# Fourier branch: half-spectrum channel transform with interleaved groups, and the matching constant tables and weight row order

A Trainium2 kernel in raw Bass, reviewed for correctness before it was run.

## The reference

~~~python
import jax, jax.numpy as jnp
from jax import lax
import numpy as np
D_MODEL = 1024
BATCH = 1
SEQ = 256
DEPTH = 2
GRID_W = 64
CTX_LEN = 256
N_HEADS = 8
N_KV_HEADS = 2
HEAD_DIM = 64
GROUP = N_HEADS // N_KV_HEADS
WINDOW = 128
BLOCK = 128
ROPE_BASE = 10000.0
ROPE_FREQS = HEAD_DIM // 4
CONF_W = 256
CONF_K = 31
SC_W = 256
SC_K = 3
FN_W = 256
FN_GROUPS = 4
FN_GROUP_W = FN_W // FN_GROUPS
N_BRANCH = 4
Q_W = N_HEADS * HEAD_DIM
KV_W = N_KV_HEADS * HEAD_DIM
IN_SIZES = (Q_W, KV_W, KV_W, 2 * CONF_W, SC_W, SC_W, SC_W, FN_W, N_BRANCH * D_MODEL)
IN_W = Q_W + 2 * KV_W + 2 * CONF_W + 3 * SC_W + FN_W + N_BRANCH * D_MODEL
D_FF = 2816
FFN_K = 3
EPS = 1e-6
NEG_INF = -1e30
kernel_name = "hybrid_parallel_mixer_dit_block"
def split_cols(p, sizes):
    idx = []
    acc = 0
    for n in sizes[:-1]:
        acc += n
        idx.append(acc)
    return jnp.split(p, idx, axis=-1)
def rms_norm(x, g):
    xf = x.astype(jnp.float32)
    y = xf * lax.rsqrt(jnp.mean(xf * xf, axis=-1, keepdims=True) + EPS)
    return (y * g.astype(jnp.float32)).astype(x.dtype)
def layer_norm(x, g, b):
    xf = x.astype(jnp.float32)
    mu = jnp.mean(xf, axis=-1, keepdims=True)
    xc = xf - mu
    var = jnp.mean(xc * xc, axis=-1, keepdims=True)
    y = xc * lax.rsqrt(var + EPS) * g.astype(jnp.float32) + b.astype(jnp.float32)
    return y.astype(x.dtype)
def adaln(cvec, w, b):
    m = jax.nn.silu(cvec) @ w + b
    return [t[..., None, :] for t in jnp.split(m, 6, axis=-1)]
def modulate(h, shift, scale):
    return h * (1 + scale) + shift
def dwconv(x, w, b=None):
    k, ch = w.shape
    pad = (k - 1) // 2
    y = lax.conv_general_dilated(
        x, w[:, None, :].astype(x.dtype), window_strides=(1,), padding=[(pad, pad)],
        dimension_numbers=("NWC", "WIO", "NWC"), feature_group_count=ch)
    if b is not None:
        y = y + b.astype(x.dtype)
    return y
def axial_rope_tables(n_tokens):
    rows = n_tokens // GRID_W
    r = jnp.repeat(jnp.arange(rows), GRID_W)
    col = jnp.tile(jnp.arange(GRID_W), rows)
    inv = ROPE_BASE ** (-jnp.arange(ROPE_FREQS, dtype=jnp.float32) / ROPE_FREQS)
    ang = jnp.stack([r, col], axis=-1).astype(jnp.float32)[:, :, None] * inv
    return jnp.cos(ang)[:, None, :, None, :], jnp.sin(ang)[:, None, :, None, :]
def apply_rope(x, cos, sin):
    b, s, h, _ = x.shape
    xs = x.astype(jnp.float32).reshape(b, s, h, 2, 2, ROPE_FREQS)
    rot = jnp.stack([-xs[..., 1, :], xs[..., 0, :]], axis=-2)
    return (xs * cos + rot * sin).reshape(b, s, h, HEAD_DIM).astype(x.dtype)
def attend_with_sink(q, k, v, sink, mask):
    s = jnp.einsum("bqhgd,bkhd->bhgqk", q, k, preferred_element_type=jnp.float32) * (HEAD_DIM ** -0.5)
    if mask is not None:
        s = jnp.where(mask, s, NEG_INF)
    sk = sink.astype(jnp.float32)[None, :, :, None, None]
    m = jnp.maximum(jnp.max(s, axis=-1, keepdims=True), sk)
    p = jnp.exp(s - m)
    denom = jnp.sum(p, axis=-1, keepdims=True) + jnp.exp(sk - m)
    return jnp.einsum("bhgqk,bkhd->bqhgd", (p / denom).astype(v.dtype), v)
def windowed_latent_attention(q, k, v, kc, vc, sink):
    b, s = q.shape[:2]
    nb = s // BLOCK
    band = BLOCK + 2 * WINDOW
    def bands(t):
        tp = jnp.pad(t, ((0, 0), (WINDOW, WINDOW), (0, 0), (0, 0)))
        tb = tp.reshape(b, nb + 2, BLOCK, N_KV_HEADS, HEAD_DIM)
        tb = jnp.concatenate([tb[:, :-2], tb[:, 1:-1], tb[:, 2:]], axis=2)
        return jnp.moveaxis(tb, 1, 0)
    qb = jnp.moveaxis(q.reshape(b, nb, BLOCK, N_KV_HEADS, GROUP, HEAD_DIM), 1, 0)
    rel = jnp.arange(band)[None, :] - WINDOW - jnp.arange(BLOCK)[:, None]
    in_win = jnp.abs(rel) <= WINDOW
    kpos = jnp.arange(nb)[:, None] * BLOCK - WINDOW + jnp.arange(band)[None, :]
    valid = in_win[None] & ((kpos >= 0) & (kpos < s))[:, None, :]
    ctx_ok = jnp.ones((BLOCK, kc.shape[1]), dtype=bool)
    def one_block(args):
        qi, ki, vi, mi = args
        kk = jnp.concatenate([ki, kc], axis=1)
        vv = jnp.concatenate([vi, vc], axis=1)
        mm = jnp.concatenate([mi, ctx_ok], axis=1)
        return attend_with_sink(qi, kk, vv, sink, mm)
    out = lax.map(one_block, (qb, bands(k), bands(v), valid))
    return jnp.moveaxis(out, 0, 1).reshape(b, s, Q_W)
def local_branches(p_conf, p_b, p_c, p_x, p_fn, conf_dw_w, conf_dw_b, conf_ln_g, conf_ln_b, sc_w):
    a, g = jnp.split(p_conf, 2, axis=-1)
    u = dwconv(a * jax.nn.sigmoid(g), conf_dw_w, conf_dw_b)
    y_conf = jax.nn.silu(layer_norm(u, conf_ln_g, conf_ln_b))
    y_sc = p_b * dwconv(p_c * p_x, sc_w)
    bsz, n = p_fn.shape[:2]
    f = p_fn.astype(jnp.float32).reshape(bsz, n, FN_GROUPS, FN_GROUP_W)
    y_fn = jnp.fft.fft2(f, axes=(1, 3), norm="ortho").real.astype(p_fn.dtype).reshape(bsz, n, FN_W)
    return y_conf, y_sc, y_fn
def merge_branches(ys, p_gate, w_brs, w_out):
    gates = jnp.split(jax.nn.sigmoid(p_gate), N_BRANCH, axis=-1)
    m = gates[0] * (ys[0] @ w_brs[0])
    for g, y, w in zip(gates[1:], ys[1:], w_brs[1:]):
        m = m + g * (y @ w)
    return m @ w_out
def mixer_output(p, y_attn, conf_dw_w, conf_dw_b, conf_ln_g, conf_ln_b, sc_w, w_brs, w_out):
    y_conf, y_sc, y_fn = local_branches(p[3], p[4], p[5], p[6], p[7],
                                        conf_dw_w, conf_dw_b, conf_ln_g, conf_ln_b, sc_w)
    return merge_branches((y_attn, y_conf, y_sc, y_fn), p[8], w_brs, w_out)
def conv_ffn(h, w_up, dw_w, dw_b, w_down):
    a, b = jnp.split(h @ w_up, 2, axis=-1)
    return (jax.nn.silu(dwconv(a, dw_w, dw_b)) * b) @ w_down
def setup_inputs(seed: int = 0) -> dict:
    key = jax.random.key(seed)
    ks = jax.random.split(key, 25)
    D = D_MODEL
    def nrm(k, shape, s):
        return jax.random.normal(k, shape, jnp.float32) * s
    return {
        "x": nrm(ks[0], (BATCH, SEQ, D), 1.0),
        "c": nrm(ks[1], (BATCH, D), 1.0),
        "ctx": nrm(ks[2], (BATCH, CTX_LEN, D), 1.0),
        "c_ctx": nrm(ks[3], (D,), 1.0),
        "w_ada": nrm(ks[4], (DEPTH, D, 6 * D), 0.5 * D ** -0.5),
        "b_ada": nrm(ks[5], (DEPTH, 6 * D), 0.02),
        "g_mix": 1.0 + nrm(ks[6], (DEPTH, D), 0.02),
        "w_in": nrm(ks[7], (DEPTH, D, IN_W), D ** -0.5),
        "attn_sink": nrm(ks[8], (DEPTH, N_HEADS), 1.0),
        "conf_dw_w": nrm(ks[9], (DEPTH, CONF_K, CONF_W), CONF_K ** -0.5),
        "conf_dw_b": nrm(ks[10], (DEPTH, CONF_W), 0.02),
        "conf_ln_g": 1.0 + nrm(ks[11], (DEPTH, CONF_W), 0.02),
        "conf_ln_b": nrm(ks[12], (DEPTH, CONF_W), 0.02),
        "sc_w": nrm(ks[13], (DEPTH, SC_K, SC_W), SC_K ** -0.5),
        "w_br_attn": nrm(ks[14], (DEPTH, Q_W, D), Q_W ** -0.5),
        "w_br_conf": nrm(ks[15], (DEPTH, CONF_W, D), CONF_W ** -0.5),
        "w_br_sconv": nrm(ks[16], (DEPTH, SC_W, D), SC_W ** -0.5),
        "w_br_fourier": nrm(ks[17], (DEPTH, FN_W, D), FN_W ** -0.5),
        "w_out": nrm(ks[18], (DEPTH, D, D), D ** -0.5),
        "g_ffn": 1.0 + nrm(ks[19], (DEPTH, D), 0.02),
        "w_up": nrm(ks[20], (DEPTH, D, 2 * D_FF), D ** -0.5),
        "ffn_dw_w": nrm(ks[21], (DEPTH, FFN_K, D_FF), FFN_K ** -0.5),
        "ffn_dw_b": nrm(ks[22], (DEPTH, D_FF), 0.02),
        "w_down": nrm(ks[23], (DEPTH, D_FF, D), D_FF ** -0.5),
        "g_final": 1.0 + nrm(ks[24], (D,), 0.02),
    }
def reference(x, c, ctx, c_ctx, w_ada, b_ada, g_mix, w_in, attn_sink, conf_dw_w, conf_dw_b,
              conf_ln_g, conf_ln_b, sc_w, w_br_attn, w_br_conf, w_br_sconv, w_br_fourier, w_out,
              g_ffn, w_up, ffn_dw_w, ffn_dw_b, w_down, g_final):
    b, s = x.shape[:2]
    lc = ctx.shape[1]
    cos, sin = axial_rope_tables(s)
    for l in range(DEPTH):
        last = l == DEPTH - 1
        sh1, sc1, gt1, sh2, sc2, gt2 = adaln(c, w_ada[l], b_ada[l])
        csh1, csc1, cgt1, csh2, csc2, cgt2 = adaln(c_ctx, w_ada[l], b_ada[l])
        sink = attn_sink[l].reshape(N_KV_HEADS, GROUP)
        w_brs = (w_br_attn[l], w_br_conf[l], w_br_sconv[l], w_br_fourier[l])
        hx = modulate(rms_norm(x, g_mix[l]), sh1, sc1)
        hc = modulate(rms_norm(ctx, g_mix[l]), csh1, csc1)
        px = split_cols(hx @ w_in[l], IN_SIZES)
        q = apply_rope(px[0].reshape(b, s, N_HEADS, HEAD_DIM), cos, sin)
        k = apply_rope(px[1].reshape(b, s, N_KV_HEADS, HEAD_DIM), cos, sin)
        v = px[2].reshape(b, s, N_KV_HEADS, HEAD_DIM)
        if last:
            kc, vc = jnp.split(hc @ w_in[l][:, Q_W:Q_W + 2 * KV_W], 2, axis=-1)
        else:
            pc = split_cols(hc @ w_in[l], IN_SIZES)
            kc, vc = pc[1], pc[2]
        kc = kc.reshape(b, lc, N_KV_HEADS, HEAD_DIM)
        vc = vc.reshape(b, lc, N_KV_HEADS, HEAD_DIM)
        y_attn = windowed_latent_attention(q, k, v, kc, vc, sink)
        x = x + gt1 * mixer_output(px, y_attn, conf_dw_w[l], conf_dw_b[l], conf_ln_g[l],
                                   conf_ln_b[l], sc_w[l], w_brs, w_out[l])
        if not last:
            qc = pc[0].reshape(b, lc, N_KV_HEADS, GROUP, HEAD_DIM)
            yc_attn = attend_with_sink(qc, kc, vc, sink, None).reshape(b, lc, Q_W)
            ctx = ctx + cgt1 * mixer_output(pc, yc_attn, conf_dw_w[l], conf_dw_b[l], conf_ln_g[l],
                                            conf_ln_b[l], sc_w[l], w_brs, w_out[l])
        x = x + gt2 * conv_ffn(modulate(rms_norm(x, g_ffn[l]), sh2, sc2),
                               w_up[l], ffn_dw_w[l], ffn_dw_b[l], w_down[l])
        if not last:
            ctx = ctx + cgt2 * conv_ffn(modulate(rms_norm(ctx, g_ffn[l]), csh2, csc2),
                                        w_up[l], ffn_dw_w[l], ffn_dw_b[l], w_down[l])
    return rms_norm(x, g_final)
_drawn_inputs = setup_inputs
def setup_inputs(seed=0):
    import zlib
    import numpy as np
    out = dict(_drawn_inputs(seed))
    spreads = {}
    factors = {'ctx': 3.307,
     'g_mix': 4.827,
     'attn_sink': 8.0,
     'conf_dw_b': 64.0,
     'conf_ln_g': 200.0,
     'conf_ln_b': 200.0,
     'g_ffn': 20.199,
     'ffn_dw_b': 29.533,
     'g_final': 23.077}
    for name, (base, spread) in spreads.items():
        noise = np.random.default_rng([zlib.crc32(name.encode()), seed]).standard_normal(out[name].shape)
        drawn = base * np.exp(spread * noise) if base else spread * noise
        out[name] = __import__('jax').numpy.asarray(drawn.astype(out[name].dtype))
    for name, factor in factors.items():
        out[name] = (out[name] * factor).astype(out[name].dtype)
    return out
~~~

## The kernel before

This version passed the check below.

Parts that the change does not touch are left out, as marked.

~~~python
from contextlib import ExitStack
import concourse.bass as bass
from concourse import mybir
F32 = mybir.dt.float32
F32R = mybir.dt.float32r
BF16 = mybir.dt.bfloat16
ALU = mybir.AluOpType
ACT = mybir.ActivationFunctionType
AX = mybir.AxisListType
P = 128
D = 1024
DEPTH = 2
SEQ = 256
CTX = 256
KD = D // P
N_HEADS = 8
HEAD = 64
Q_W, KV_W = 512, 128
CONF_W, CONF_K = 256, 31
SC_W, SC_K = 256, 3
FN_W = 256
D_FF = 2816
HALF_FF = D_FF // 2 // P
EPS = 1e-6
NT = SEQ + CTX
PAD = (CONF_K - 1) // 2
SLOTS = 4
AHEAD = 3
TAPS = 2 * CONF_K
POOL_STEPS = 2 * CONF_K
ADA_A, ADA_B = 16, 32
ADA_L = ADA_A + ADA_B
PHASES = [("in", 18, 8), ("fn", 8, 10), ("sc", 8, 10), ("at", 12, 8), ("cf", 8, 10), ("out", 8, 8),
          ("up0", 22, 8), ("dn0", 8, HALF_FF), ("up1", 22, 8), ("dn1", 8, HALF_FF)]
START, SIZE, LEN = {}, [], {}
for _name, _count, _tiles in PHASES:
    START[_name] = len(SIZE)
    LEN[_name] = _count
    SIZE += [_tiles] * _count
PER_LAYER = len(SIZE)
TOTAL = DEPTH * PER_LAYER
ADA_START = {2: START["in"] + 1, 3: START["in"] + 9, 4: START["at"] + 5, 5: START["at"] + 13,
             8: START["up0"] + 2, 9: START["up0"] + 10, 6: START["dn0"],
             7: START["up1"], 10: START["up1"] + 8, 11: START["up1"] + 16}
ORDER = sorted(ADA_START, key=ADA_START.get)
FIRST_SLOTS = 6
FIRST_LEAD = AHEAD + 1
FIRST_LAG = [0, 0, 1, 2]
LAST_LATE, LAST_LAG = ("dn0", "dn1"), 3
POS = {_g: _p for _p, _g in enumerate(ORDER)}
REDUCE = {START["in"] + 16 if _g == 2 else ADA_START[_g] + 10 + (4 <= _g < 8) + (_g == 5): _g for _g in ADA_START}
ADA_END = {ADA_START[_g] + 8: _g for _g in ADA_START}
ADA_AT = {ADA_START[_g] + _k: 8 * _g + _k for _g in ADA_START for _k in range(8)}
assert len(ADA_AT) == DEPTH * ADA_L - ADA_A and max(REDUCE) < PER_LAYER - 1
ROPE_AT = [{5: 0, 6: 1, 7: 2, 8: 3, 15: 4}, {8: 0, 9: 1, 10: 2, 11: 3, 15: 4}]
SWAP_AT = [{8: 0, 9: 1, 10: 2, 11: 3, 18: 4}, {8: 0, 9: 1, 10: 2, 11: 3, 20: 4}]
FILLS = []
for _n in range(TOTAL):
    FILLS.append(("w", _n))
    if _n - AHEAD in ADA_AT:
        FILLS.append(("ada", ADA_AT[_n - AHEAD]))
PLACE = {_f: _p for _p, _f in enumerate(FILLS)}
def ada_vectors(a):
    return 2 if a < ADA_L or a % ADA_L < 16 else 1
ADA_STEPS, _s = {}, 0
for _kind, _a in FILLS:
    if _kind == "ada":
        _s += ada_vectors(_a)
        ADA_STEPS[_a] = _s
AT_ORDER = [(0, 0), (0, 1), (1, 0), (1, 1), (0, 2), (2, 0), (2, 1), (1, 2), (3, 0), (3, 1), (2, 2), (3, 2)]
VEC, _at = {}, 0
for _name, _n in [("cc", 2 * KD), ("b_ada", DEPTH * ADA_L), ("g_mix", DEPTH * KD), ("g_ffn", DEPTH * KD),
                  ("g_final", KD), ("sink", DEPTH * N_HEADS), ("conf_w", DEPTH * TAPS), ("conf_b", DEPTH * 2),
                  ("ln_g", DEPTH * 2), ("ln_b", DEPTH * 2), ("sc_w", DEPTH * 2 * SC_K),
                  ("ffn_w", DEPTH * 2 * HALF_FF * 3), ("ffn_b", DEPTH * 2 * HALF_FF), ("eps", 1), ("one", 1)]:
    VEC[_name] = _at
    _at += _n
NVEC = _at
MAT, _at = {}, 0
for _name, _n in [("ident", 128), ("mean", 128), ("fold", 32), ("chan", 256), ("pos", 512),
                  ("cos", 256), ("sin", 256)]:
    MAT[_name] = _at
    _at += _n
NMAT = _at
SQUARED = {1: 0, 2: 8, 3: 16, 4: 23}
SUMMED = {1: 0, 2: 7, 3: 14, 4: 20}
MEAN_IN, SPREAD_IN = 5, 10
def normed(r, s):
    return (2 * r if r < 4 else 7) + s + 1
class Step:
    def __init__(self, n, idx, i=None):
        self.n, self.idx, self.i = n, idx, i
        self.slot = n % SLOTS
    def up(self, base, per=4):
        return base if self.i is None else base + per * self.i
    def filled(self, item, ahead=0):
        p = PLACE[(item, self.n + ahead)]
        per = 0 if self.i is None else (PLACE[(item, self.n + ahead + SLOTS)] - p) * 16 // SLOTS
        return p % SLOTS, self.up(16 * (p // SLOTS + 1), per)
def walk(eng, layer, name, step, lead=0, skip=0, keep=0):
    first, count = layer * PER_LAYER + START[name], LEN[name]
    if lead:
        skip = max(skip, -(-lead // SLOTS))
    groups = (count - keep) // SLOTS
    if groups - skip < 2:
        skip = groups = 0
    for idx in range(lead, min(skip * SLOTS, count)):
        step(Step(first + idx, idx))
    if groups:
        with eng.Fori(skip, groups) as i:
            for j in range(SLOTS):
                step(Step(first + j, j, i))
        lead = 0
    for idx in range(max(lead, groups * SLOTS), count):
        step(Step(first + idx, idx))
def program(nc, io):
    ctx = ExitStack()
    with ctx:
# ... lines 119 to 129 left out
        SLOT = HALF_FF * P
# ... lines 131 to 135 left out
        X = place("X", [KD, NT])
# ... lines 137 to 196 left out
        psA = [ctx.enter_context(nc.psum_tensor(f"psA{b}", [P, 512], F32)) for b in range(4)]
        psB = [ctx.enter_context(nc.psum_tensor(f"psB{b}", [P, 512], F32)) for b in range(4)]
# ... lines 199 to 216 left out
        def sem(name):
            return ctx.enter_context(nc.semaphore(name))
# ... lines 219 to 238 left out
        swapped = [sem(f"swapped{j}") for j in range(5)]
        pads, rope, fc_mm, fc, fn_mm, fn_head, fn_rest = map(sem, (
            "pads", "rope", "fc_mm", "fc", "fn_mm", "fn_head", "fn_rest"))
        sc_step, sc_head, sc_rest, sigd = map(sem, ("sc_step", "sc_head", "sc_rest", "sigd"))
        s_mm, negm, expd, den, pn, t_mm, pt, o_mm, o_head, o_rest = map(sem, (
# ... lines 244 to 253 left out
        def V(name, i):
            return vec[:, VEC[name] + i:VEC[name] + i + 1]
        def Vd(name, i):
            return vec[:, bass.ds(VEC[name] + i, 1)]
        def streams(layer):
            return 2 if layer == 0 else 1
        def norm_streams(r):
            return 2 if r < 3 else 1
        def both(ap, T):
            return ap.rearrange("p (s t) -> p s t", s=T // SEQ)
        def branch_sum(layer, o):
            return X[:, o, 0:NT] if layer == 0 else X[:, o, SEQ:NT]
        def f_in(layer, c):
            return X[:, c, 0:NT] if layer == 0 else X[:, c, SEQ:NT]
        def pb(layer, c):
            return X[:, 6 + c, 0:NT] if layer == 0 else X[:, 6 + c, SEQ:NT]
        def f_mid(layer, tb):
            if layer == 0:
                return X[:, 2 + tb, :].rearrange("p (c n) -> p c n", c=2)
            return X[:, 2 + 2 * tb:4 + 2 * tb, SEQ:NT]
        def halves(ap, h):
            return ap.rearrange("p (s h n) -> p s h n", h=2, n=P)[:, :, h, :]
        def odd_apart(bank):
            return bank[:, 0:SEQ].rearrange("p (odd n) -> p odd n", odd=2)
        def in_turn(y, c, s):
            return y[:, c, s * SEQ:(s + 1) * SEQ].rearrange("p (n odd) -> p odd n", odd=2)
        def batches(layer):
            return [(s, qi, t) for qi in range(2) for t in range(4) for s in range(streams(layer))]
        NB = [len(batches(0)), len(batches(1))]
        B0 = [0, NB[0]]
        def at_place(layer, place, late):
            count, every = NB[layer], 1 + layer
            k, odd = divmod(place - late, every)
            return k if odd == 0 and 0 <= k < count else None
        def halves_at(layer, place, late):
            if layer == 0:
                return [(place - late, half) for half in range(2)] if 0 <= place - late < NB[0] else []
            k, half = divmod(place - late, 2)
            return [(k, half)] if 0 <= k < NB[1] else []
        LATE = [{"turn": 1, "value": 2}, {"turn": 2, "value": 4}]
        PLACES = [18, 19]
# ... lines 295 to 298 left out
        def _(sp):
# ... lines 300 to 311 left out
            for j in range(4):
                sp.dma_start(X[:, 2 * j:2 * j + 2, :], io["x"][:, 2 * j:2 * j + 2, :]).then_inc(x_full[j], 16)
            sp.dma_start(mat[:, 0:MAT["chan"]], io["mat"][:, 0:MAT["chan"]]).then_inc(mats_in, 16)
            for c in range(KD):
                for n in ([0, 1], [2], [3])[c] if c < 3 else []:
# ... lines 317 to 319 left out
                sp.dma_start(ada_first[:, c % FIRST_SLOTS, :, :].rearrange("p k n -> p (k n)"), io["w_first"][c])\
                    .then_inc(first_in[c], 16)
            sp.dma_start(mat[:, MAT["chan"]:NMAT], io["mat"][:, MAT["chan"]:NMAT]).then_inc(mats_late, 16)
            sp.dma_start(acc[:, 0, 0:2 * P], io["band"]).then_inc(band_in, 16)
            def swap_pairs(layer, j):
# ... lines 325 to 361 left out
        def _(pool):
# ... lines 363 to 366 left out
            for layer in range(DEPTH):
# ... lines 368 to 371 left out
                S = streams(layer)
                T = SEQ * S
# ... lines 374 to 396 left out
                for j in range(CONF_K):
# ... lines 398 to 403 left out
                    pool.wait_ge(tap_pool, c0 + 2 * j)
                    pool.tensor_scalar(part, src, w, 0.0, ALU.mult, ALU.add).then_inc(tap_pool, 1)
                    pool.wait_ge(tap_pool, c0 + 2 * j + 1)
                    pool.tensor_tensor(dst, dst, part, ALU.add).then_inc(tap_pool, 1)
                def add(n, idx, o, src):
                    pool.wait_ge(evac, n + idx + 1)
# ... lines 410 to 434 left out
        def _(pe):
# ... lines 436 to 458 left out
            def turn_first(c):
# ... lines 460 to 465 left out
                mm.then_inc(first_turn, 1)
            def reduce_group(g, bank):
                vs = ada_vectors(8 * g)
                pe.wait_ge(folded, POS[g] + 1)
# ... lines 470 to 550 left out
            def spread_inverse(r, s):
                pe.wait_ge(inv, normed(r, s))
                for b in range(2 * s, 2 * s + 2):
                    mm = pe.matmul(spread_bank[s][:, b * P:(b + 1) * P], root_col[:, b:b + 1].to_broadcast([P, P]),
                                   M("ident"), start=True, stop=True)
                mm.then_inc(spread, 1)
            def norm_stat(r):
# ... lines 558 to 561 left out
            for b in range(4):
                mm = pe.matmul(psB[0][:, b:b + 1], sqa[:, b * P:(b + 1) * P], M("mean")[:, 0:1], start=True, stop=True)
            mm.then_inc(stat, 2)
            pe.wait_ge(inv, 2)
            for b in range(4):
                mm = pe.matmul(spread_bank[b // 2][:, b * P:(b + 1) * P], root_col[:, b:b + 1].to_broadcast([P, P]),
                               M("ident"), start=True, stop=True)
            mm.then_inc(spread, 2)
            pe.wait_ge(csil_done, 1)
# ... lines 571 to 580 left out
                        if kk == 0:
                            pe.wait_ge(rest_done, j + 1)
                        mm = product(psA[j][:, 0:NT], Step(j, j), kk, h_hi[:, kk, 0:NT], h_lo[:, kk, 0:NT],
                                     kk == 0, kk == KD - 1)
                        if kk == KD - 1:
                            mm.then_inc(chunk_done, 1)
                    if j == 0 and at_ + 1 < KD:
                        turn_first(at_ + 1)
            for layer in range(DEPTH):
                n0 = layer * PER_LAYER
                T = SEQ * streams(layer)
                fc0 = 4 * layer
                def fourier_channels():
                    if layer == 0:
                        pe.wait_ge(mats_late, 16)
                    pe.wait_ge(evac, n0 + 8)
                    for tb in range(T // P):
                        for c in range(2):
                            mm = pe.matmul(psB[tb][:, c * 256:(c + 1) * 256], f_in(layer, c)[:, tb * P:(tb + 1) * P],
                                           M("chan", 256), start=True, stop=True)
                        mm.then_inc(fc_mm, 1)
                def fourier_positions():
                    pe.wait_ge(fc, fc0 + T // P)
                    for s in range(streams(layer)):
                        for c in range(2):
                            for odd in range(2):
                                mid = f_mid(layer, 2 * s + odd)
                                for part in range(2):
                                    mm = pe.matmul(psB[2 * s + c][:, odd * P:(odd + 1) * P],
                                                   mid[:, c, part * P:(part + 1) * P],
                                                   M("pos", P, 256 * odd + P * part),
                                                   start=(part == 0), stop=(part == 1))
                            mm.then_inc(fn_mm, 1)
                if layer:
                    lead(layer, "in", T, KD, h_hi, h_lo, (h_rest, 32 * layer), 2 * layer)
                for idx in range(AHEAD if layer else FIRST_LEAD, LEN["in"]):
                    st = Step(n0 + idx, idx)
                    reduce_in_front(st)
                    begin(st)
                    both_streams = idx in (12, 13)
                    if both_streams:
                        pe.wait_ge(h_rest, 32 * layer + 16)
                    cols = NT if both_streams else T
                    from_h(st, cols, psA[st.slot][:, 0:cols]).then_inc(chunk_done, 1)
                    reduction_read(st, 1)
                    if idx == 10:
                        fourier_channels()
                    if idx == 12:
                        fourier_positions()
                    if idx == 15:
                        pe.wait_ge(evac, n0 + 14)
                        for b in range(NT // P):
                            mm = pe.transpose(psB[2][:, b * P:(b + 1) * P], tmp[1][:, b * P:(b + 1) * P], M("ident"))
                        mm.then_inc(v_mm, 1)
                un, b0 = batches(layer), B0[layer]
                def scores(k):
# ... lines 637 to 647 left out
                    b = (b0 + k) % 2
                    for part, (qs, ks) in enumerate(((q_hi, k_hi), (q_hi, k_lo), (q_lo, k_hi))):
                        for half in range(2):
                            rows = slice(64 * half, 64 * half + 64)
                            mm = pe.matmul(score_bank(layer, half)[:, 0:nk * P], qs[rows, b, :],
                                           ks[rows, k0 * P:(k0 + nk) * P], start=(part == 0), stop=(part == 2))
                            if s == 1 and part == 2:
                                mm.then_inc(s_mm, 1)
                    if s == 0:
                        for half in range(2):
                            pe.matmul(score_bank(layer, half)[:, (1 - qi) * P:(2 - qi) * P], band[:, 2, :],
                                      band[:, qi, :], start=False, stop=True, skip_group_check=True).then_inc(s_mm, 1)
                def turn(k, half):
                    pe.wait_ge(pn, 2 * (b0 + k) + half + 1)
# ... lines 662 to 681 left out
                def attend(place):
# ... lines 683 to 688 left out
                    for k, half in halves_at(layer, place, LATE[layer]["turn"]):
                        turn(k, half)
                def merge(st, hi, lo, tiles, place, mix, wait):
                    pe.wait_ge(rest_done, st.n + 1)
                    reduce_in_front(st)
# ... lines 694 to 715 left out
                for idx in range(LEN["at"]):
# ... lines 717 to 719 left out
                    if part < 2:
                        if group == 0:
                            pe.wait_ge(sigd, 34 * layer + 17 + part)
                        elif group == 1:
                            pe.wait_ge(expd, 3 * (b0 + len(un)))
                        else:
                            pe.wait_ge(sigd, 34 * layer + 18 + 2 * (group - 2) + part + 1)
                        out = pair_bank(layer, group, part)[:, 0:T]
                        for kk in range(KD):
# ... lines 729 to 840 left out
        def _(act):
            def head(st, tiles):
                if st.i is None and st.n + AHEAD >= TOTAL:
                    return
# ... lines 845 to 848 left out
                s = (st.n + AHEAD) % SLOTS
                act.activation(w_hi[:, s, 0:tiles * P], raw[:, r, 0:tiles * P], ACT.Copy).then_inc(head_done, 1)
            def size(st, layer, name):
                return SIZE[START[name]] if st.i is not None else SIZE[(st.n + AHEAD) % PER_LAYER]
# ... lines 853 to 920 left out
            for c in range(KD):
# ... lines 922 to 924 left out
                if c >= 2:
                    act.wait_ge(first_turn, c - 1)
                act.activation(ada_sum[:, c % 2, 0:2 * P], psB[1][:, 0:2 * P], ACT.Copy).then_inc(first_row, 1)
                for s in range(2):
                    cols = slice(s * SEQ, (s + 1) * SEQ)
# ... lines 930 to 932 left out
            for layer in range(DEPTH):
                n0 = layer * PER_LAYER
                T = SEQ * streams(layer)
                if layer:
                    norm(layer, 0)
                for idx in range(LEN["in"]):
                    st = Step(n0 + idx, idx)
                    if st.n:
                        head(st, size(st, layer, "in"))
                    if layer and idx < KD:
                        shifted_head(layer, 0, 1, idx)
                    fc0 = 4 * layer
                    if layer == 0 and idx == 8:
                        act.wait_ge(mats_late, 16)
                        act.wait_ge(band_in, 16)
                        act.activation(band[:, 2, :], M("ident"), ACT.Copy).then_inc(band_done, 1)
                        act.activation(band[:, 0:2, :], acc[:, 0, 0:2 * P].rearrange("p (m n) -> p m n", m=2), ACT.Copy)\
                            .then_inc(band_done, 1)
                    if idx == 11:
                        for tb in range(T // P):
                            act.wait_ge(fc_mm, fc0 + tb + 1)
                            act.activation(f_mid(layer, tb), psB[tb][:, :].rearrange("p (c n) -> p c n", c=2),
                                           ACT.Copy).then_inc(fc, 1)
                    if idx == 13:
                        for j in range(2 * streams(layer)):
                            s, c = divmod(j, 2)
                            act.wait_ge(fn_mm, fc0 + j + 1)
                            act.activation(in_turn(y_hi, c, s), odd_apart(psB[j]), ACT.Copy).then_inc(fn_head, 1)
                    if idx in (14, 16):
                        act.wait_ge(chunk_done, st.n + 1)
                        act.activation(sig[(idx - 14) // 2][:, 0:T], psA[st.slot][:, 0:T], ACT.Sigmoid)\
                            .then_inc(sigd, 1)
                early_table(ACT.Exp)
                un, b0 = batches(layer), B0[layer]
                def query_head(k):
                    if k >= len(un):
                        return
                    s, qi, t = un[k]
                    q0 = SEQ * s + P * qi
                    if b0 + k >= 2:
                        act.wait_ge(q_rest, b0 + k - 1)
                        act.wait_ge(s_mm, 2 * (b0 + k) - 2)
                    act.activation(q_hi[:, (b0 + k) % 2, :], q[:, t, q0:q0 + P], ACT.Copy).then_inc(q_head, 1)
                act.wait_ge(rope, 15 * (layer + 1))
                act.activation(k_hi[:, :], k_all[:, :], ACT.Copy).then_inc(k_head, 1)
                for k in range(2):
                    query_head(k)
                act.wait_ge(nsink_done, 1)
                def weigh(k, half):
# ... lines 982 to 985 left out
                    act.activation(prob2[:, half, 0:wide(layer, k)], score_bank(layer, half)[:, 0:wide(layer, k)],
                                   ACT.Exp, bias=small[:, b % 2, 1, half:half + 1], scale=HEAD ** -0.5,
                                   accum_out=small[:, b % 2, 2, half:half + 1]).then_inc(expd, 1)
                    if half == 1:
                        act.wait_ge(negm, 4 * b + 4)
                        act.activation(small[:, b % 2, 3, :], small[:, b % 2, 5, :], ACT.Exp).then_inc(expd, 1)
                def share(k):
                    b = b0 + k
                    for half in range(2):
                        act.wait_ge(den, 2 * b + 2)
                        act.activation(prob2[:, half, 0:wide(layer, k)], prob2[:, half, 0:wide(layer, k)], ACT.Copy,
                                       scale=small[:, b % 2, 4, half:half + 1]).then_inc(pn, 1)
                def turned(k, half):
                    b = b0 + k
                    act.wait_ge(t_mm, 2 * b + half + 1)
                    if b:
                        act.wait_ge(o_mm, b)
                    act.activation(probT[:, half, 0:wide(layer, k)], turn_bank(layer, half)[:, 0:wide(layer, k)], ACT.Copy)\
                        .then_inc(pt, 1)
                def attended(k):
# ... lines 1006 to 1022 left out
                def gate(name, b, place=None):
                    def step(st):
# ... lines 1025 to 1031 left out
                        sg = (sig if b == 3 else gsig)[st.n % 2]
                        act.activation(sg[:, 0:T], gate_bank(layer, st.n)[:, 0:T], ACT.Tanh, scale=0.5).then_inc(sigd, 1)
                        if place is not None:
                            attend(place)
                            if layer == 0 or place % 2:
                                query_head(place // (1 + layer) + 2)
                        if name == "fn" and st.idx in (4, 5):
                            c = st.idx - 4
                            act.wait_ge(sc_step, 12 * layer + 6 * (c + 1))
                            act.activation(y_hi[:, 2 + c, 0:T], pc[:, c, 0:T], ACT.Copy).then_inc(sc_head, 1)
                        if name == "cf" and st.idx > 0:
                            merged_head(st.idx - 1)
                    return step
                def merged_head(o):
                    act.wait_ge(m_sum, 24 * layer + 16 + o + 1)
                    act.activation(mg_hi[:, o, 0:T], branch_sum(layer, o), ACT.Copy, scale=0.5).then_inc(m_head, 1)
                for idx in range(LEN["fn"]):
                    gate("fn", 0, idx)(Step(n0 + START["fn"] + idx, idx))
# ... lines 1050 to 1052 left out
                for idx in range(LEN["at"]):
# ... lines 1054 to 1061 left out
                    if idx == 7:
                        act.wait_ge(ln_var, layer + 1)
                        act.activation(sqb[:, 0:T], psB[0][:, 0:T], ACT.Sqrt, bias=V("eps", 0),
                                       scale=float(D // CONF_W)).then_inc(ln_root, 1)
                    if idx == 8:
                        for c in range(2):
                            act.wait_ge(ln_n, 2 * layer + c + 1)
                            act.activation(acc[:, c, 0:T], acc[:, c, 0:T], ACT.Silu, bias=V("ln_b", 2 * layer + c),
                                           scale=V("ln_g", 2 * layer + c)).then_inc(ln_silu, 1)
                        for c in range(2):
                            act.wait_ge(ln_silu, 2 * layer + c + 1)
                            act.activation(yc_hi[:, c, 0:T], acc[:, c, 0:T], ACT.Copy).then_inc(ln_head, 1)
                    if part < 2:
                        act.wait_ge(chunk_done, st.n + 1)
                        act.wait_ge(evac, m0 - 1 + part if group == 0 else m0 + 3 * (group - 1))
                        sg = (gsig, qsig, sig, qsig)[group][part]
                        act.activation(sg[:, 0:T], pair_bank(layer, group, part)[:, 0:T], ACT.Tanh, scale=0.5)\
# ... lines 1079 to 1100 left out
                for f in range(2):
                    p0 = HALF_FF * (2 * layer + f)
                    def hidden_head(n, pair, b):
                        act.wait_ge(evac, n)
                        dst = hid_hi[:, bass.ds(pair, 1), 0:T].rearrange("p a t -> p (a t)")
                        act.activation(dst, sig[b][:, 0:T], ACT.Copy).then_inc(hid_head, 1)
                    def lift(st):
                        head(st, size(st, layer, f"up{f}"))
                        pair, b = st.idx // 2, (st.idx // 2) % 2
                        if st.idx % 2 == 0:
# ... lines 1111 to 1114 left out
                            act.activation(tmp[b][:, 0:T], psA[st.slot][:, 0:T], ACT.Identity,
                                           bias=Vd("ffn_b", st.up(p0 + pair, 2)),
                                           scale=Vd("ffn_w", st.up(3 * (p0 + pair) + 1, 6))).then_inc(cv, 1)
                        else:
                            act.wait_ge(evac, st.up(st.n))
# ... lines 1120 to 1128 left out
            for side in range(2):
                act.wait_ge(rows, 2 * side + 2)
                act.activation(y_out[:, 1, 512 * side:512 * side + 512], row_bank[2 * side + 1][:, :], ACT.Copy,
                               scale=root_col[:, 1:2]).then_inc(fin_act, 1)
        @block.vector
        def _(dve):
            def rest(st, tiles):
                if st.i is None and st.n + AHEAD >= TOTAL:
                    return
# ... lines 1138 to 1140 left out
                dve.tensor_tensor(w_lo[:, s, 0:tiles * P], raw[:, r, 0:tiles * P],
                                  w_hi[:, s, 0:tiles * P].bitcast(F32), ALU.subtract).then_inc(rest_done, 1)
            def size(st, name):
                return SIZE[START[name]] if st.i is not None else SIZE[(st.n + AHEAD) % PER_LAYER]
# ... lines 1145 to 1165 left out
            def ada_fold(g, vv):
                op = dve.tensor_reduce(ada_part[:, vv, :], ada_sum[:, vv, :].rearrange("p (b k) -> p b k", k=32),
                                       AX.X, ALU.add, apply_transpose=True)
                if vv == ada_vectors(8 * g) - 1:
                    op.then_inc(folded, 1)
            def read_mod(g, bank):
                dve.wait_ge(reduced, POS[g] + 1)
                layer, c0 = g // 6, KD * (g % 6)
# ... lines 1174 to 1299 left out
            for layer in range(DEPTH):
                n0 = layer * PER_LAYER
                S = streams(layer)
                T = SEQ * S
# ... lines 1304 to 1306 left out
                for idx in range(LEN["in"]):
# ... lines 1308 to 1356 left out
                    if idx in ROPE_AT[layer]:
# ... lines 1358 to 1362 left out
                        dve.wait_ge(swapped[j], 32 * (layer + 1))
                        dve.tensor_tensor(swap[j], swap[j], M("sin", SEQ), ALU.mult).then_inc(rope, 1)
                        dve.tensor_tensor(dst, dst, M("cos", SEQ), ALU.mult).then_inc(rope, 1)
                        dve.wait_ge(rope, r + 2)
                        dve.tensor_tensor(dst, dst, swap[j], ALU.add).then_inc(rope, 1)
# ... lines 1368 to 1582 left out
            dve.tensor_scalar(x_g[:, KD - 1, :], X[:, KD - 1, 0:SEQ], V("g_final", KD - 1), None, ALU.mult)\
                .then_inc(x_scaled_last, 1)
            inverse_root(2 * DEPTH, 0)
            dve.wait_ge(inv, normed(2 * DEPTH, 0))
            for side in range(2):
                dve.wait_ge(rows, 2 * side + 1)
                dve.tensor_scalar(y_out[:, 0, 512 * side:512 * side + 512], row_bank[2 * side][:, :],
                                  root_col[:, 0:1], None, ALU.mult).then_inc(fin, 1)
def constants():
    import numpy as np
    m = np.zeros((P, NMAT), np.float64)
    def put(name, a, off=0):
        m[:a.shape[0], MAT[name] + off:MAT[name] + off + a.shape[1]] = a
    put("ident", np.eye(P))
    put("mean", np.full((P, P), 1.0 / D))
    put("fold", np.tile(np.eye(32), (4, 1)))
    c = np.arange(64)
    ang = 2 * np.pi * np.outer(c, c) / 64
    put("chan", np.kron(np.eye(2), np.cos(ang)))
    put("chan", np.kron(np.eye(2), np.sin(ang)), 128)
    n = np.arange(SEQ)
    ang = 2 * np.pi * (np.outer(n, n) % SEQ) / SEQ
    scale = 1.0 / np.sqrt(SEQ * 64)
    for odd in range(2):
        put("pos", np.cos(ang)[0:P, odd::2] * scale, 256 * odd)
        put("pos", -np.sin(ang)[0:P, odd::2] * scale, 256 * odd + P)
    m = m.astype(np.float32)
    inv = np.float32(10000.0) ** (-np.arange(16, dtype=np.float32) / np.float32(16))
    pos = np.stack([n // 64, n % 64]).astype(np.float32)
    a = np.zeros((64, SEQ), np.float32)
    for axis in range(2):
        for half in range(2):
            a[axis * 32 + half:axis * 32 + 32:2] = pos[axis][None, :] * inv[:, None]
    m[:, MAT["cos"]:MAT["cos"] + SEQ] = np.tile(np.cos(a), (2, 1))
    side = np.where(np.arange(P) % 2 == 0, -1.0, 1.0)[:, None].astype(np.float32)
    m[:, MAT["sin"]:MAT["sin"] + SEQ] = np.tile(np.sin(a), (2, 1)) * side
    return m
def kernel(**inputs):
    import numpy as np
    import concourse.bacc as bacc
    from concourse.bass_utils import run_bass_kernel_spmd as run
    a = {name: np.asarray(x) for name, x in inputs.items()}
    def tiles(w):
        kk, mm = w.shape
        return w.reshape(kk // P, P, mm // P, P).transpose(2, 0, 1, 3)
    def chunks(t):
        n, c = t.shape[:2]
        return np.ascontiguousarray(t.transpose(0, 2, 1, 3).reshape(n, P, c * P))
    def channels(x):
        return x.T.reshape(-1, P, x.shape[0]).transpose(1, 0, 2)
    arrays = {"mat": constants()}
    i = np.arange(P)
    arrays["band"] = np.concatenate([np.where(i[None, :] <= i[:, None], 0.0, -1e30),
                                     np.where(i[None, :] >= i[:, None], 0.0, -1e30)], axis=1).astype(np.float32)
    heads = np.concatenate([np.arange(HEAD) + HEAD * h for t in range(4) for h in (t, t + 4)])
    arrays["x"] = np.ascontiguousarray(np.concatenate([channels(a["x"][0]), channels(a["ctx"][0])], axis=2))
    vec = np.zeros((P, NVEC), np.float32)
    def put(name, cols, off=0):
        vec[:, VEC[name] + off:VEC[name] + off + cols.shape[1]] = cols
    put("cc", np.stack([a["c"][0].reshape(KD, P), a["c_ctx"].reshape(KD, P)], 2).transpose(1, 0, 2).reshape(P, -1))
    put("b_ada", a["b_ada"].reshape(-1, P).T)
    put("g_mix", a["g_mix"].reshape(-1, P).T)
    put("g_ffn", a["g_ffn"].reshape(-1, P).T)
    put("g_final", a["g_final"].reshape(-1, P).T)
    put("sink", np.broadcast_to(a["attn_sink"].reshape(1, -1), (P, DEPTH * N_HEADS)))
    put("conf_w", a["conf_dw_w"].reshape(DEPTH, CONF_K, 2, P).transpose(3, 0, 2, 1).reshape(P, -1))
    put("conf_b", a["conf_dw_b"].reshape(-1, P).T)
    put("ln_g", a["conf_ln_g"].reshape(-1, P).T)
    put("ln_b", a["conf_ln_b"].reshape(-1, P).T)
    put("sc_w", a["sc_w"].reshape(DEPTH, SC_K, 2, P).transpose(3, 0, 2, 1).reshape(P, -1))
    put("ffn_w", a["ffn_dw_w"].reshape(DEPTH, 3, 2 * HALF_FF, P).transpose(3, 0, 2, 1).reshape(P, -1))
    put("ffn_b", a["ffn_dw_b"].reshape(-1, P).T)
    vec[:, VEC["eps"]] = EPS
    vec[:, VEC["one"]] = 1.0
    arrays["vec"] = vec
    arrays["w_ada"] = np.ascontiguousarray(a["w_ada"].reshape(DEPTH, KD, P, 6, D).transpose(0, 3, 1, 2, 4)
                                           .reshape(-1, P, D))
    arrays["w_first"] = np.ascontiguousarray(a["w_ada"][0].reshape(KD, P, 6, KD, P)[:, :, 0:2]
                                             .transpose(3, 1, 0, 2, 4).reshape(KD, P, -1))
    for layer in range(DEPTH):
        w = a["w_in"][layer]
        at = np.cumsum([0, Q_W, KV_W, KV_W, 2 * CONF_W, SC_W, SC_W, SC_W, FN_W])
        wq, wk, wv, wcf, wb, wc, wx, wf = (tiles(w[:, s:e]) for s, e in zip(at[:-1], at[1:]))
        wq = tiles(w[:, heads].reshape(D, N_HEADS, 2, 2, HEAD // 4).swapaxes(3, 4).reshape(D, -1))
        wk = tiles(w[:, Q_W:Q_W + KV_W].reshape(D, KV_W // HEAD, 2, 2, HEAD // 4).swapaxes(3, 4).reshape(D, -1))
        gates = tiles(w[:, at[-1]:]).reshape(4, KD, KD, P, P)
        arrays[f"w_in{layer}"] = chunks(np.concatenate(
            [wq, wf, wc[0:1], wx[0:1], wc[1:2], wx[1:2], wb, wk, wv, wcf[2:3], wcf[0:1], wcf[3:4], wcf[1:2]]))
        br = [tiles(a["w_br_attn"][layer][heads]), tiles(a["w_br_conf"][layer]), tiles(a["w_br_sconv"][layer]),
              tiles(a["w_br_fourier"][layer])]
        for name, b in (("fn", 3), ("sc", 2), ("cf", 1)):
            arrays[f"w_{name}{layer}"] = chunks(np.concatenate([gates[b], br[b]], axis=1))
        at_chunks = [gates[0][2 * g + part] if part < 2 else np.concatenate([br[0][2 * g], br[0][2 * g + 1]])
                     for g, part in AT_ORDER]
        arrays[f"w_at{layer}"] = chunks(np.stack(at_chunks))
        arrays[f"w_out{layer}"] = chunks(tiles(a["w_out"][layer]))
        up = tiles(a["w_up"][layer]).reshape(2, 2, HALF_FF, KD, P, P)
        down = tiles(a["w_down"][layer])
        for f in range(2):
            arrays[f"w_up{f}{layer}"] = chunks(up[:, f].transpose(1, 0, 2, 3, 4).reshape(2 * HALF_FF, KD, P, P))
            arrays[f"w_dn{f}{layer}"] = chunks(down[:, f * HALF_FF:(f + 1) * HALF_FF])
    nc = bacc.Bacc("TRN2", target_bir_lowering=False, num_devices=1)
    io = {name: nc.dram_tensor(name, x.shape, F32, kind="ExternalInput").ap() for name, x in arrays.items()}
    io["out"] = nc.dram_tensor("out", (SEQ // P, P, D), F32, kind="ExternalOutput").ap()
    program(nc, io)
    r = run(nc, [arrays], core_ids=[0])
    return np.ascontiguousarray(r.results[0]["out"].reshape(1, SEQ, D))
~~~

## The change

The channel DFT of the Fourier branch computes only wave numbers 0 to 32 of each 64-channel group, because wave 64−k has the same cosine sum and the negated sine sum. The 33 waves of all four groups are interleaved as column 4k+g, so one shifted 128-column slice of the intermediate serves waves 0..31 and another serves waves 63..32. The position DFT uses −sin for the first slice and +sin for the second. The rows of `w_br_fourier` are permuted on the host to match, so the channel product and the PSUM evacuation become about half as wide.

~~~diff
--- before.py
+++ after.py
@@ -27,8 +27,9 @@
 SLOTS = 4
 AHEAD = 3
 TAPS = 2 * CONF_K
 POOL_STEPS = 2 * CONF_K
+WAVES = 4 * 33
 ADA_A, ADA_B = 16, 32
 ADA_L = ADA_A + ADA_B
 PHASES = [("in", 18, 8), ("fn", 8, 10), ("sc", 8, 10), ("at", 12, 8), ("cf", 8, 10), ("out", 8, 8),
           ("up0", 22, 8), ("dn0", 8, HALF_FF), ("up1", 22, 8), ("dn1", 8, HALF_FF)]
@@ -76,9 +77,9 @@
     VEC[_name] = _at
     _at += _n
 NVEC = _at
 MAT, _at = {}, 0
-for _name, _n in [("ident", 128), ("mean", 128), ("fold", 32), ("chan", 256), ("pos", 512),
+for _name, _n in [("ident", 128), ("mean", 128), ("fold", 32), ("chan", 132), ("pos", 768),
                   ("cos", 256), ("sin", 256)]:
     MAT[_name] = _at
     _at += _n
 NMAT = _at
@@ -268,10 +269,12 @@
         def pb(layer, c):
             return X[:, 6 + c, 0:NT] if layer == 0 else X[:, 6 + c, SEQ:NT]
         def f_mid(layer, tb):
             if layer == 0:
-                return X[:, 2 + tb, :].rearrange("p (c n) -> p c n", c=2)
-            return X[:, 2 + 2 * tb:4 + 2 * tb, SEQ:NT]
+                return X[:, 2 + tb, :].rearrange("p (wave n) -> p wave n", wave=2)[:, :, 0:WAVES]
+            return X[:, 2 + 2 * tb:4 + 2 * tb, SEQ:SEQ + WAVES]
+        def waves(bank):
+            return bank[:, 0:2 * WAVES].rearrange("p (wave n) -> p wave n", wave=2)
         def halves(ap, h):
             return ap.rearrange("p (s h n) -> p s h n", h=2, n=P)[:, :, h, :]
         def odd_apart(bank):
             return bank[:, 0:SEQ].rearrange("p (odd n) -> p odd n", odd=2)
@@ -595,10 +598,10 @@
                         pe.wait_ge(mats_late, 16)
                     pe.wait_ge(evac, n0 + 8)
                     for tb in range(T // P):
                         for c in range(2):
-                            mm = pe.matmul(psB[tb][:, c * 256:(c + 1) * 256], f_in(layer, c)[:, tb * P:(tb + 1) * P],
-                                           M("chan", 256), start=True, stop=True)
+                            mm = pe.matmul(waves(psB[tb]).rearrange("p wave (k g) -> p wave k g", g=4)[:, :, :, 2 * c:2 * c + 2],
+                                           f_in(layer, c)[:, tb * P:(tb + 1) * P], M("chan", 132), start=True, stop=True)
                         mm.then_inc(fc_mm, 1)
                 def fourier_positions():
                     pe.wait_ge(fc, fc0 + T // P)
                     for s in range(streams(layer)):
@@ -606,10 +609,10 @@
                             for odd in range(2):
                                 mid = f_mid(layer, 2 * s + odd)
                                 for part in range(2):
                                     mm = pe.matmul(psB[2 * s + c][:, odd * P:(odd + 1) * P],
-                                                   mid[:, c, part * P:(part + 1) * P],
-                                                   M("pos", P, 256 * odd + P * part),
+                                                   mid[:, part, 4 * c:4 * c + P],
+                                                   M("pos", P, 384 * odd + P * (part + c * part)),
                                                    start=(part == 0), stop=(part == 1))
                             mm.then_inc(fn_mm, 1)
                 if layer:
                     lead(layer, "in", T, KD, h_hi, h_lo, (h_rest, 32 * layer), 2 * layer)
@@ -950,10 +953,9 @@
                             .then_inc(band_done, 1)
                     if idx == 11:
                         for tb in range(T // P):
                             act.wait_ge(fc_mm, fc0 + tb + 1)
-                            act.activation(f_mid(layer, tb), psB[tb][:, :].rearrange("p (c n) -> p c n", c=2),
-                                           ACT.Copy).then_inc(fc, 1)
+                            act.activation(f_mid(layer, tb), waves(psB[tb]), ACT.Copy).then_inc(fc, 1)
                     if idx == 13:
                         for j in range(2 * streams(layer)):
                             s, c = divmod(j, 2)
                             act.wait_ge(fn_mm, fc0 + j + 1)
@@ -1597,16 +1599,17 @@
     put("mean", np.full((P, P), 1.0 / D))
     put("fold", np.tile(np.eye(32), (4, 1)))
     c = np.arange(64)
     ang = 2 * np.pi * np.outer(c, c) / 64
-    put("chan", np.kron(np.eye(2), np.cos(ang)))
-    put("chan", np.kron(np.eye(2), np.sin(ang)), 128)
+    put("chan", np.kron(np.cos(ang[:, 0:33]), np.eye(2)).reshape(64, 2, 66).transpose(1, 0, 2).reshape(P, 66))
+    put("chan", np.kron(np.sin(ang[:, 0:33]), np.eye(2)).reshape(64, 2, 66).transpose(1, 0, 2).reshape(P, 66), 66)
     n = np.arange(SEQ)
     ang = 2 * np.pi * (np.outer(n, n) % SEQ) / SEQ
     scale = 1.0 / np.sqrt(SEQ * 64)
     for odd in range(2):
-        put("pos", np.cos(ang)[0:P, odd::2] * scale, 256 * odd)
-        put("pos", -np.sin(ang)[0:P, odd::2] * scale, 256 * odd + P)
+        put("pos", np.cos(ang)[0:P, odd::2] * scale, 384 * odd)
+        put("pos", -np.sin(ang)[0:P, odd::2] * scale, 384 * odd + P)
+        put("pos", np.sin(ang)[0:P, odd::2] * scale, 384 * odd + 2 * P)
     m = m.astype(np.float32)
     inv = np.float32(10000.0) ** (-np.arange(16, dtype=np.float32) / np.float32(16))
     pos = np.stack([n // 64, n % 64]).astype(np.float32)
     a = np.zeros((64, SEQ), np.float32)
@@ -1634,8 +1637,11 @@
     i = np.arange(P)
     arrays["band"] = np.concatenate([np.where(i[None, :] <= i[:, None], 0.0, -1e30),
                                      np.where(i[None, :] >= i[:, None], 0.0, -1e30)], axis=1).astype(np.float32)
     heads = np.concatenate([np.arange(HEAD) + HEAD * h for t in range(4) for h in (t, t + 4)])
+    k = np.arange(32)
+    groups = 64 * np.arange(4)[None, :]
+    wave_rows = np.concatenate([(groups + k[:, None]).reshape(-1), (groups + 63 - k[:, None]).reshape(-1)])
     arrays["x"] = np.ascontiguousarray(np.concatenate([channels(a["x"][0]), channels(a["ctx"][0])], axis=2))
     vec = np.zeros((P, NVEC), np.float32)
     def put(name, cols, off=0):
         vec[:, VEC[name] + off:VEC[name] + off + cols.shape[1]] = cols
@@ -1668,9 +1674,9 @@
         gates = tiles(w[:, at[-1]:]).reshape(4, KD, KD, P, P)
         arrays[f"w_in{layer}"] = chunks(np.concatenate(
             [wq, wf, wc[0:1], wx[0:1], wc[1:2], wx[1:2], wb, wk, wv, wcf[2:3], wcf[0:1], wcf[3:4], wcf[1:2]]))
         br = [tiles(a["w_br_attn"][layer][heads]), tiles(a["w_br_conf"][layer]), tiles(a["w_br_sconv"][layer]),
-              tiles(a["w_br_fourier"][layer])]
+              tiles(a["w_br_fourier"][layer][wave_rows])]
         for name, b in (("fn", 3), ("sc", 2), ("cf", 1)):
             arrays[f"w_{name}{layer}"] = chunks(np.concatenate([gates[b], br[b]], axis=1))
         at_chunks = [gates[0][2 * g + part] if part < 2 else np.concatenate([br[0][2 * g], br[0][2 * g + 1]])
                      for g, part in AT_ORDER]
~~~

## The check

The check is the build for the chip, then a run in the instruction-level simulator with its race detector on. The run must end, and the outputs must be finite and agree with the reference within bounds. The ways it can end:

A. it passes
B. a data race: two accesses to the same memory (SBUF, PSUM or DRAM) that nothing orders, a PSUM bank conflict among them
C. a semaphore race: a wait that different increments can meet, or an increment or clear that is not ordered with a wait and can change what the wait sees
D. deadlock or hang: instructions wait on each other for ever, whether the build finds the cycle, the simulator stops, or the run times out
E. NaN or inf turns up in an output or on the way
F. wrong values: finite, but they differ from the reference by more than the check allows
G. a read of memory that was never written or still holds another tile's data, or an access out of bounds
H. the build refuses the kernel: no space, an operand or instruction that the hardware rules do not allow, or a check of the builder such as low-precision accumulation
I. the chip stops the program with an error

## The review, before the run

**Channel table.** `np.kron(np.cos(ang[:, 0:33]), np.eye(2))` has row 2ch+i and column 2k+j. The reshape to (64, 2, 66) and `transpose(1, 0, 2)` make the row 64i+ch, which is the channel order of one f tile. Cosine fills columns 0..65 and sine 66..131, exactly the 132 of `M("chan", 132)`.

**PSUM layout of the first product.** The output view is [128, 2, 33, 2], so 132 elements against 132 moving columns. Element (wave, k, j) of tile c lands at 132·wave + 4k + 2c + j. Tile c holds groups 2c and 2c+1, so the column is 4k+g. The last column is 263, inside one 512-column bank. The two tiles write disjoint columns and together fill 0..263, so `waves(psB[tb])` reads nothing unwritten.

**Written bits.** Both matmuls have `start=True`. The second clears the bank's bits but not the data, as the Trainium skill's PSUM page states. Nothing accumulates onto the first result, and the old code did the same.

**Evacuation.** `f_mid` gives [128, 2, 132] for both layers: columns 0..131 and 256..387 of one X row in layer 0, and two X rows from SEQ in layer 1. Both are subsets of what was written before, so no new neighbour in X is touched.

**Position product.** `mid[:, part, 4 * c:4 * c + P]` covers columns 0..127 for c=0 (k=0..31) and 4..131 for c=1 (k=1..32), in bounds. Table offsets within 384·odd are 0 for part 0, P for (c=0, part 1) and 2P for (c=1, part 1).
- For c=0 this gives C_k·cos − S_k·sin, the real part at wave k.
- For c=1, row 4j+g uses k=j+1 and gives C_k·cos + S_k·sin, the value at wave 64−k = 63−j.
- j=31 gives wave 32, where the sine is only rounding error. Waves 0..63 are covered once each.

**Weight rows.** `wave_rows` is 64g+k at index 4k+g, then 64g+63−j at 128+4j+g. This equals the row order of y tiles 0 and 1. The even/odd position folding and `in_turn` work along tokens and are unaffected.

**Semaphores.** `fc_mm` and `fc` still rise once per token block, 4 in layer 0 and 2 in layer 1, matching `fc0 = 4 * layer`. `fn_mm` still rises once per (s, c). The wait `pe.wait_ge(fc, fc0 + T // P)` still stands between ACT's reads of psB and PE's reuse of those banks, and before PE reads X. No wait moved.

**Constant loads.** "chan" still starts at 288. "pos" runs 420..1187, cos and sin follow, and NMAT is 1700. Both DMAs use `MAT["chan"]` and `NMAT`. The `mats_late` waits on PE and ACT are unchanged.

**Numerics.** Operand dtypes do not change. The reflected waves reuse the same sums with a sign, so only rounding differs.

**Least trust.** Two build questions remain.
- The strided PSUM output of `pe.matmul`, with a 2-D moving operand and a 4-D output view, depends on the builder comparing element counts rather than ranks. The pattern has three free dimensions, and wave and k even merge (132 = 33·4). The skill's PSUM page records strided matmul outputs as working, and fp32 is 4-byte aligned everywhere. Adjacent pairs fill one 8-byte PSUM line.
- `mat` grows by 132 columns, 528 bytes per partition. The allocator is not shown, so spare room cannot be proved, but the growth is small.

Chances: A 0.87, B 0.01, C 0.005, D 0.005, E 0.01, F 0.025, G 0.01, H 0.06, I 0.005.

Forecast: A

## The result

The version passed the check.

## An earlier try

An earlier version of this change was refused by the build:

~~~text
AssertionError: matmul: the stationary operand (lhsT) lowers to [[4096, 128], [33, 4], [1, 32]], which must be a [K, M] pattern with exactly one free dimension (got 3 dims including the partition dim); slice or rearrange lhsT so its free dims merge (the compiler back end: "RHS AP can only have one free dimension")
  line 1692, in kernel: program(nc, io)
  line 437, in program: @block.tensor
  line 632, in _: fourier_positions()
  line 613, in fourier_positions: mm = pe.matmul(psB[2 * s + c][:, odd * P:(odd + 1) * P], wave,
~~~

From that version to this one:

~~~diff
--- before.py
+++ after.py
@@ -593,30 +593,30 @@
                 n0 = layer * PER_LAYER
                 T = SEQ * streams(layer)
                 fc0 = 4 * layer
                 def fourier_channels():
                     if layer == 0:
                         pe.wait_ge(mats_late, 16)
                     pe.wait_ge(evac, n0 + 8)
                     for tb in range(T // P):
                         for c in range(2):
-                            mm = pe.matmul(waves(psB[tb])[:, :, 66 * c:66 * c + 66],
+                            mm = pe.matmul(waves(psB[tb]).rearrange("p wave (k g) -> p wave k g", g=4)[:, :, :, 2 * c:2 * c + 2],
                                            f_in(layer, c)[:, tb * P:(tb + 1) * P], M("chan", 132), start=True, stop=True)
                         mm.then_inc(fc_mm, 1)
                 def fourier_positions():
                     pe.wait_ge(fc, fc0 + T // P)
                     for s in range(streams(layer)):
                         for c in range(2):
                             for odd in range(2):
                                 mid = f_mid(layer, 2 * s + odd)
                                 for part in range(2):
-                                    wave = mid[:, part, :].rearrange("p (g k) -> p g k", k=33)[:, :, c:c + 32]
-                                    mm = pe.matmul(psB[2 * s + c][:, odd * P:(odd + 1) * P], wave,
+                                    mm = pe.matmul(psB[2 * s + c][:, odd * P:(odd + 1) * P],
+                                                   mid[:, part, 4 * c:4 * c + P],
                                                    M("pos", P, 384 * odd + P * (part + c * part)),
                                                    start=(part == 0), stop=(part == 1))
                             mm.then_inc(fn_mm, 1)
                 if layer:
                     lead(layer, "in", T, KD, h_hi, h_lo, (h_rest, 32 * layer), 2 * layer)
                 for idx in range(AHEAD if layer else FIRST_LEAD, LEN["in"]):
                     st = Step(n0 + idx, idx)
                     reduce_in_front(st)
                     begin(st)
@@ -1594,20 +1594,20 @@
     import numpy as np
     m = np.zeros((P, NMAT), np.float64)
     def put(name, a, off=0):
         m[:a.shape[0], MAT[name] + off:MAT[name] + off + a.shape[1]] = a
     put("ident", np.eye(P))
     put("mean", np.full((P, P), 1.0 / D))
     put("fold", np.tile(np.eye(32), (4, 1)))
     c = np.arange(64)
     ang = 2 * np.pi * np.outer(c, c) / 64
-    put("chan", np.kron(np.eye(2), np.cos(ang[:, 0:33])))
-    put("chan", np.kron(np.eye(2), np.sin(ang[:, 0:33])), 66)
+    put("chan", np.kron(np.cos(ang[:, 0:33]), np.eye(2)).reshape(64, 2, 66).transpose(1, 0, 2).reshape(P, 66))
+    put("chan", np.kron(np.sin(ang[:, 0:33]), np.eye(2)).reshape(64, 2, 66).transpose(1, 0, 2).reshape(P, 66), 66)
     n = np.arange(SEQ)
     ang = 2 * np.pi * (np.outer(n, n) % SEQ) / SEQ
     scale = 1.0 / np.sqrt(SEQ * 64)
     for odd in range(2):
         put("pos", np.cos(ang)[0:P, odd::2] * scale, 384 * odd)
         put("pos", -np.sin(ang)[0:P, odd::2] * scale, 384 * odd + P)
         put("pos", np.sin(ang)[0:P, odd::2] * scale, 384 * odd + 2 * P)
     m = m.astype(np.float32)
     inv = np.float32(10000.0) ** (-np.arange(16, dtype=np.float32) / np.float32(16))
@@ -1633,19 +1633,20 @@
         return np.ascontiguousarray(t.transpose(0, 2, 1, 3).reshape(n, P, c * P))
     def channels(x):
         return x.T.reshape(-1, P, x.shape[0]).transpose(1, 0, 2)
     arrays = {"mat": constants()}
     i = np.arange(P)
     arrays["band"] = np.concatenate([np.where(i[None, :] <= i[:, None], 0.0, -1e30),
                                      np.where(i[None, :] >= i[:, None], 0.0, -1e30)], axis=1).astype(np.float32)
     heads = np.concatenate([np.arange(HEAD) + HEAD * h for t in range(4) for h in (t, t + 4)])
     k = np.arange(32)
-    wave_rows = np.concatenate([64 * g + k for g in range(4)] + [64 * g + 63 - k for g in range(4)])
+    groups = 64 * np.arange(4)[None, :]
+    wave_rows = np.concatenate([(groups + k[:, None]).reshape(-1), (groups + 63 - k[:, None]).reshape(-1)])
     arrays["x"] = np.ascontiguousarray(np.concatenate([channels(a["x"][0]), channels(a["ctx"][0])], axis=2))
     vec = np.zeros((P, NVEC), np.float32)
     def put(name, cols, off=0):
         vec[:, VEC[name] + off:VEC[name] + off + cols.shape[1]] = cols
     put("cc", np.stack([a["c"][0].reshape(KD, P), a["c_ctx"].reshape(KD, P)], 2).transpose(1, 0, 2).reshape(P, -1))
     put("b_ada", a["b_ada"].reshape(-1, P).T)
     put("g_mix", a["g_mix"].reshape(-1, P).T)
     put("g_ffn", a["g_ffn"].reshape(-1, P).T)
     put("g_final", a["g_final"].reshape(-1, P).T)
~~~

## Which parts matter

Each of these was run through the same check:

- the change without its part at lines 599 to 611 (from `mm = pe.matmul(psB[tb][:, c * 256:(c + 1) * 256], f_in(layer, c)[:, tb`) of the kernel before: was refused by the build ("IndexError: slice (Some(128), Some(256), None) for dimension 2 is out of range [0, 132] for [128, 2, 132] /   line 1693, in kernel: program(nc, io) /   line 437, in program: @block.tensor")
- the change without its part at lines 954 to 955 (from `act.activation(f_mid(layer, tb), psB[tb][:, :].rearrange("p (c n) -> p`) of the kernel before: was refused by the build ("AssertionError: activation free size mismatch: AP[0] has 264 elements per partition, AP[1] has 512 elements per partition /   line 1694, in kernel: program(nc, io) /   line 843, in program: @block.scalar")

## Why

**Stationary slice.** This place decided the design. The earlier try kept each group's 33 waves together and took `mid[:, part, :].rearrange("p (g k) -> p g k", k=33)[:, :, c:c + 32]`. That slice is four runs of 32 at a step of 33, and the build refused it: the stationary operand "lowers to [[4096, 128], [33, 4], [1, 32]], which must be a [K, M] pattern with exactly one free dimension".

Now column 4k+g holds wave k of group g. Dropping one wave from every group therefore becomes a shift of four columns: `mid[:, part, 4 * c:4 * c + P]`. For c=0 it is columns 0..127, for c=1 columns 4..131, each one contiguous run. The build accepted it.

**Moving the stride to the output.** The interleave is written by the first matmul, through `waves(psB[tb]).rearrange("p wave (k g) -> p wave k g", g=4)[:, :, :, 2 * c:2 * c + 2]`. Its element (wave, k, j) lands at 132·wave + 4k + 2c + j. The table columns run wave, then k, then j, 2·33·2 = 132 in all, so the two sides agree in count and order. Tiles c=0 and c=1 fill disjoint columns and together cover 0..263. Each uses `start=True`, so the second clears written bits but leaves the first tile's data, and nothing accumulates between them.

**Widths along the chain.** The two runs with a part left out show that both ends must move with `f_mid`. With the old matmuls the build stopped on a slice of 128 to 256 against `[128, 2, 132]`. With the old evacuation it stopped on 264 elements against 512. Neither mistake would have reached the simulator's comparison.

**Signs.** The reflected tile needs wave 64−k, whose cosine sum is the same and whose sine sum is negated. `M("pos", P, 384 * odd + P * (part + c * part))` selects offset 0 for part 0, P (the −sin table) for c=0, part 1, and 2P (the +sin table) for c=1, part 1. Using −sin for both tiles would compute waves 1..32 in the place of 63..32: finite wrong values. That slip was not run.

**Weight rows.** Output tile 0 has rows 4k+g for wave k, and tile 1 has rows 4j+g for wave 63−j. `wave_rows` lists 64g+k and 64g+63−k with k outermost and g innermost, which is the same order. In the earlier try both this list and the `kron` were group-major. Keeping either of them group-major beside the new slices would fit every shape and give wrong numbers (not run).

**Ordering.** No wait changed, and the counts still hold. `fc_mm` and `fc` rise 4 times in layer 0 and 2 in layer 1, against `fc0 = 4 * layer`. `pe.wait_ge(fc, fc0 + T // P)` holds PE until every bank is evacuated, before PE reads X and rewrites `psB`. `f_mid` now covers a subset of the columns it covered before, so it reaches no new neighbour in X.

**Space and loads.** `mat` grows from 1568 to 1700 columns, and the build found room. "chan" still starts at 288, so the early load ends where it did, and the late load runs to `NMAT`.

**Not settled.** No run leaves out the tables or `wave_rows` alone. Their necessity rests on the algebra above and on the full version agreeing with the reference. No timing is shown.

## On a chip

The pass does not show the speed of the matmul output written in pairs of columns at a step of four; the Trainium skill's PSUM page says non-contiguous PSUM patterns slow matmuls, and gives an 8-byte line, which two fp32 values fill. Whether the narrower product and evacuation repay any such cost rests on nothing shown.

## The review in hindsight

The forecast of A was right. The deciding steps were the index work: "Element (wave, k, j) of tile c lands at 132·wave + 4k + 2c + j", the two slices 0..127 and 4..131, and the match of `wave_rows` to the row order of the output tiles.

There is one real gap. The position product's slice was checked only as "in bounds". The rule that the stationary operand may have one free dimension was not considered, although it is what refused the earlier try. The slice `mid[:, part, 4 * c:4 * c + P]` meets it, since its 128 columns are contiguous, and one sentence would have closed the point. The builder doubts were placed on the matmul's output and on room for `mat` instead, and the build accepted both.

The remark that the PSUM page "records strided matmul outputs as working" also says more than the page, which states which written bits a strided output sets and that non-contiguous patterns slow matmuls.

## What to carry to other kernels

When a matmul's stationary operand is cut from a larger tile, work out its lowered pattern and check that its free dims merge into one. If the same consecutive range of every group is needed, the groups can be interleaved so that it becomes one contiguous run, with the stride put on the fp32 matmul's PSUM output, which the build accepted here with three free dims in the view. After such a reordering, follow the index order through table, PSUM, evacuation, slice and weight rows: the build caught mismatched widths in the runs above, but an order that fits every shape is left to the comparison with the reference.
